# A change to a kernel

A Trainium2 kernel in Tile. Each change is traced through the code before it is run; then its result is given, and at the end why.

## The inputs

From the reference program:

~~~python
D_MODEL = 1024
BATCH = 1
SEQ = 4096
DEPTH = 1
A_DK = 128
A_DV = 128
A_HEADS = D_MODEL // (2 * A_DV)
CONV_K = 4
B_DK = 128
B_DV = 128
B_HEADS = D_MODEL // (2 * B_DV)
ROPE_BASE = 10000.0
CHUNK = 64
N_GROUPS = 8
EXPERTS_PER_GROUP = 8
N_EXPERTS = N_GROUPS * EXPERTS_PER_GROUP
TOP_K = 2
D_EXPERT = 256
EPS = 1e-6
A_QK = A_HEADS * A_DK
A_V = A_HEADS * A_DV
A_CONV = 2 * A_QK + A_V
B_QK = B_HEADS * B_DK
B_V = B_HEADS * B_DV
D_MIX = A_V + B_V
IN_SIZES = (A_QK, A_QK, A_V, A_V, A_HEADS, A_HEADS, B_QK, B_QK, B_V, B_V)
D_IN = sum(IN_SIZES)
kernel_name = "hybrid_deltanet_retention_hmoe"
_drawn_inputs = setup_inputs
def setup_inputs(seed: int = 0) -> dict:
    key = jax.random.key(seed)
    ks = jax.random.split(key, 20)
    f32 = jnp.float32
    def nrm(k, shape, scale):
        return jax.random.normal(k, shape, f32) * scale
    def gain(k, shape):
        return 1.0 + 0.02 * jax.random.normal(k, shape, f32)
    x = nrm(ks[0], (BATCH, SEQ, D_MODEL), 1.0)
    attn_norm = gain(ks[1], (DEPTH, D_MODEL))
    w_in = nrm(ks[2], (DEPTH, D_MODEL, D_IN), D_MODEL ** -0.5)
    conv_a = nrm(ks[3], (DEPTH, CONV_K, A_CONV), CONV_K ** -0.5)
    a_log = jnp.log(jax.random.uniform(ks[4], (DEPTH, A_HEADS), f32, 1.0, 16.0))
    dt = jnp.exp(jax.random.uniform(ks[5], (DEPTH, A_HEADS), f32, math.log(1e-3), math.log(1e-1)))
    dt_bias = dt + jnp.log(-jnp.expm1(-dt))
    norm_a = gain(ks[6], (DEPTH, A_DV))
    norm_b = gain(ks[7], (DEPTH, B_V))
    w_out = nrm(ks[8], (DEPTH, D_MIX, D_MODEL), D_MIX ** -0.5)
    ffn_norm = gain(ks[9], (DEPTH, D_MODEL))
    w_router_group = nrm(ks[10], (DEPTH, D_MODEL, N_GROUPS), D_MODEL ** -0.5)
    w_router_expert = nrm(ks[11], (DEPTH, D_MODEL, N_EXPERTS), D_MODEL ** -0.5)
    w_gate = nrm(ks[12], (DEPTH, N_EXPERTS, D_MODEL, D_EXPERT), D_MODEL ** -0.5)
    w_up = nrm(ks[13], (DEPTH, N_EXPERTS, D_MODEL, D_EXPERT), D_MODEL ** -0.5)
    w_down = nrm(ks[14], (DEPTH, N_EXPERTS, D_EXPERT, D_MODEL), D_EXPERT ** -0.5)
    final_norm = gain(ks[15], (D_MODEL,))
    return {"x": x, "attn_norm": attn_norm, "w_in": w_in, "conv_a": conv_a,
            "a_log": a_log, "dt_bias": dt_bias, "norm_a": norm_a, "norm_b": norm_b,
            "w_out": w_out, "ffn_norm": ffn_norm, "w_router_group": w_router_group,
            "w_router_expert": w_router_expert, "w_gate": w_gate, "w_up": w_up,
            "w_down": w_down, "final_norm": final_norm}
def setup_inputs(seed=0):
    import zlib
    import numpy as np
    out = dict(_drawn_inputs(seed))
    spreads = {}
    factors = {'norm_a': 14.963, 'norm_b': 15.061, 'final_norm': 8.196, 'ffn_norm': 5.98}
    for name, (base, spread) in spreads.items():
        noise = np.random.default_rng([zlib.crc32(name.encode()), seed]).standard_normal(out[name].shape)
        drawn = base * np.exp(spread * noise) if base else spread * noise
        out[name] = jnp.asarray(drawn.astype(out[name].dtype))
    for name, factor in factors.items():
        out[name] = (out[name] * factor).astype(out[name].dtype)
    return out
~~~

## The kernel

This version passes the check below. Parts that the changes do not touch are left out, as marked.

~~~python
import math
from contextlib import ExitStack
import numpy as np
import concourse.bass as bass
import concourse.tile as tile
from concourse import mybir
F32 = mybir.dt.float32
F32R = mybir.dt.float32r
BF = mybir.dt.bfloat16
I32 = mybir.dt.int32
AF = mybir.ActivationFunctionType
OP = mybir.AluOpType
PSUM = bass.MemoryType.PSUM
DRAM = bass.MemoryType.DRAM
P = 128
D = 1024
KC = D // P
T = 512
NT = T // P
EPS = 1e-6
# ... lines 21 to 24 left out
NEXP, NGRP, EPG, DE = 64, 8, 8, 256
LEVELS = (1, 2, 4, 8, 16, 32, 64)
C_ID, C_UT, C_ONE, C_NEG = 0, 128, 256, 384
# ... lines 28 to 31 left out
C_N = C_CB + 512
def constants(S):
    i = np.arange(P)
    J, I = np.meshgrid(i, i, indexing="ij")
# ... lines 36 to 54 left out
def rows(ap, off, pat):
    return bass.AP(tensor=ap.tensor, offset=ap.offset + off, ap=pat)
def mixer(tc, x, attn_norm, w_in, conv_a, a_log, dt_bias, norm_a, norm_b, cst, rope, mixed):
    nc = tc.nc
    S = x.shape[-2]
    DIN = w_in.shape[-1]
    with ExitStack() as ctx:
        cp = ctx.enter_context(tc.tile_pool(name="c", bufs=1))
        wp = ctx.enter_context(tc.tile_pool(name="w", bufs=2))
        xp = ctx.enter_context(tc.tile_pool(name="x", bufs=2))
        hp = ctx.enter_context(tc.tile_pool(name="h", bufs=1))
        gp = ctx.enter_context(tc.tile_pool(name="g", bufs=2))
        sp = ctx.enter_context(tc.tile_pool(name="s", bufs=2))
        pacc = ctx.enter_context(tc.tile_pool(name="pa", bufs=2, space=PSUM))
        ptr = ctx.enter_context(tc.tile_pool(name="pt", bufs=2, space=PSUM))
        psm = ctx.enter_context(tc.tile_pool(name="ps", bufs=4, space=PSUM))
        C = cp.tile([P, C_N], F32, name="cst")
        nc.sync.dma_start(C, cst)
        ident = C[:, C_ID:C_ID + P]
# ... lines 74 to 80 left out
        pp = ptr.tile([P, 512], F32, name="tr")
# ... lines 82 to 93 left out
        ex = cp.tile([P, 16], F32, name="ex")
# ... lines 95 to 102 left out
        hh = hp.tile([P, KC, T], F32R, name="hh")
        hl = hp.tile([P, KC, T], F32R, name="hl")
        def load_w(c0, n):
            wh = wp.tile([P, KC, 264], F32R, name="wh")
            wl = wp.tile([P, KC, 264], F32R, name="wl")
            for k in range(KC):
                if k % 4 == 0:
                    raw = wp.tile([P, 4, 264], F32, name="wraw")
                    nc.sync.dma_start(raw[:, :, :n], rows(w_in, c0 + k * P * DIN, [[DIN, P], [P * DIN, 4], [1, n]]))
                sc = pcol[:, 48 + k:49 + k]
# ... lines 113 to 118 left out
            a = pacc.tile([P, T], F32, name="acc")
# ... lines 120 to 127 left out
            a = pacc.tile([P, T], F32, name="acc")
# ... lines 129 to 134 left out
        def silu_gate(a, nrm, n):
            th = gp.tile([P, 256], F32, name="th", bufs=1)
# ... lines 137 to 141 left out
        def norm_out(po, e, gs, t0, col):
            ss = sp.tile([P, 2], F32, name="ss", bufs=4)
            jk = sp.tile([P, P], BF, name="jk", bufs=2)
# ... lines 145 to 165 left out
                    tr = ptr.tile([P, 4, P], F32, name="tr")
# ... lines 167 to 242 left out
def gdn_pair(tc, sb, pr, co, gs, qkv, vt, L):
    nc = tc.nc
    sp, gp, ptr, psm, ex, Sa = L["sp"], L["gp"], L["ptr"], L["psm"], L["ex"], L["Sa"]
    ident, neg, C, norm_out = L["ident"], L["neg"], L["C"], L["norm_out"]
    BETA, GC, NEGC, EGC, DEC, ELAST = range(6)
    t0 = sb * T
    col = lambda w, c, h: co[:, w, 4 * c + h:4 * c + h + 1]
# ... lines 250 to 254 left out
    jk = sp.tile([P, P], BF, name="jk", bufs=2)
    for i, h in enumerate(hs):
        tr = ptr.tile([P, NT, P], F32, name="tr")
# ... lines 258 to 262 left out
        tr = ptr.tile([P, NT, P], F32, name="tr")
# ... lines 264 to 276 left out
    at, qd, am = [], [], []
    for i, h in enumerate(hs):
        tr = ptr.tile([P, NT, P], F32, name="tr")
# ... lines 280 to 283 left out
        tr = ptr.tile([P, NT, P], F32, name="tr")
# ... lines 285 to 293 left out
        a_ = gp.tile([P, NT, P], F32, name="at")
# ... lines 295 to 308 left out
    X, U = [None, None], [None, None]
    idb = ident[:, None, :].to_broadcast([P, NT, P])
    for li, m in enumerate(LEVELS):
# ... lines 312 to 317 left out
        for i in range(2):
# ... lines 319 to 321 left out
                tr = ptr.tile([P, NT, P], F32, name="tr")
                for c in range(NT):
                    nc.tensor.transpose(tr[:, c], u[:, c], ident)
                xx = gp.tile([P, NT, P], F32, name="X")
# ... lines 326 to 331 left out
            ws = gp.tile([P, NT, P], F32, name="ws")
# ... lines 333 to 342 left out
    for c in range(NT):
# ... lines 344 to 361 left out
        for i, h in enumerate(hs):
            nc.tensor.matmul(pS[:, i], kd[:, i, c], y[:, i], start=True, stop=True)
        for i, h in enumerate(hs):
            nc.vector.scalar_tensor_tensor(Sa[:, h], Sa[:, h], col(ELAST, c, h), pS[:, i], op0=OP.mult, op1=OP.add)
        norm_out(po, tk[:, EQ, c::4], gs[c], t0 + c * P, 256 * pr)
def ret_pair(tc, sb, pr, L):
    nc = tc.nc
    sp, gp, ptr, psm, Sb = L["sp"], L["gp"], L["ptr"], L["psm"], L["Sb"]
    ident, utri, C, norm_out = L["ident"], L["utri"], L["C"], L["norm_out"]
    load_w, proj_n, silu_gate, rope, nrow = L["load_w"], L["proj_n"], L["silu_gate"], L["rope"], L["nrow"]
    t0 = sb * T
    hs = (2 * pr, 2 * pr + 1)
    rt = gp.tile([P, NT, 192], F32, name="rt")
    nc.sync.dma_start(rt, rows(rope, t0 * 192, [[192, P], [P * 192, NT], [1, 192]]))
    qk = []
    for c0 in (QB, KB):
        w = load_w(c0 + 256 * pr, 256)
        for i in range(NT):
            a = proj_n(w, i, 256)[:, :256].rearrange("p (h s d) -> p h s d", h=2, s=2)
            b = sp.tile([P, 2, 2, 64], F32, name="rb")
# ... lines 382 to 384 left out
            nc.vector.tensor_tensor(o.rearrange("p h s d -> p (h s) d"), a.rearrange("p h s d -> p (h s) d"),
                                    cos[:, None, :].to_broadcast([P, 4, 64]), op=OP.mult)
            for s in range(2):
                nc.vector.tensor_tensor(b[:, :, s], a[:, :, 1 - s], sin[:, s:s + 1].to_broadcast([P, 2, 64]), op=OP.mult)
            nc.gpsimd.tensor_tensor(o.rearrange("p h s d -> p (h s d)"), o.rearrange("p h s d -> p (h s d)"),
                                    b.rearrange("p h s d -> p (h s d)"), op=OP.add)
            qk.append(o.rearrange("p h s d -> p h (s d)"))
    vs = []
    w = load_w(VB + 256 * pr, 256)
    for i in range(NT):
        a = proj_n(w, i, 256)
        v = gp.tile([P, 2, P], F32, name="rv", bufs=5)
        for j, h in enumerate(hs):
            nc.scalar.activation(v[:, j], a[:, j * P:j * P + P], AF.Copy, scale=C[:, C_CV + h:C_CV + h + 1])
        vs.append(v)
    w = load_w(GB + 256 * pr, 256)
    gs = []
    for i in range(NT):
        a = proj_n(w, i, 256)
        gs.append(silu_gate(a, nrow[:, 128 + 256 * pr:384 + 256 * pr].rearrange("p (a b) -> p a b", a=1), 1))
    for c in range(NT):
        q, k = qk[c], qk[NT + c]
        tr = ptr.tile([P, 4, P], F32, name="tr")
        for j in range(2):
            nc.tensor.transpose(tr[:, j], q[:, j], ident)
            nc.tensor.transpose(tr[:, 2 + j], k[:, j], ident)
        qkt = gp.tile([P, 4, P], F32, name="qkt")
        nc.scalar.activation(qkt, tr, AF.Copy)
# ... lines 413 to 416 left out
        nc.vector.tensor_tensor(am, pA, utri[:, None, :].to_broadcast([P, 2, P]), op=OP.mult)
        po = psm.tile([P, 2, P], F32, name="sm")
        for j, h in enumerate(hs):
            nc.tensor.matmul(po[:, j], qkt[:, j], Sb[:, h], start=True, stop=False)
            nc.tensor.matmul(po[:, j], am[:, j], vs[c][:, j], start=False, stop=True)
        pS = psm.tile([P, 2, P], F32, name="sm")
        for j, h in enumerate(hs):
            nc.tensor.matmul(pS[:, j], k[:, j], vs[c][:, j], start=True, stop=True)
        s = Sb[:, hs[0]:hs[0] + 2]
        nc.vector.tensor_tensor(s, pS, s, op=OP.add)
# ... lines 427 to 439 stand in the diff
    c = np.zeros((P, C2_N), np.float32)
    c[:64, C2_LT:C2_LT + 64] = i[None, :64] < i[:64, None]
    c[:, C2_I64:C2_I64 + 64] = i[None, :64]
    c[:, C2_TH:C2_TH + 32] = 128.0 * i[None, :32]
    c[:, C2_REV:C2_REV + 8] = 8.0 - i[None, :8]
    c[:, C2_P] = i
# ... lines 446 to 453 stand in the diff
        self.hi, self.lo = hi, lo
def mm3(nc, out, pairs):
    n = len(pairs)
    for i, (a, b) in enumerate(pairs):
        nc.tensor.matmul(out, a.hi, b.hi, start=(i == 0), stop=False)
        nc.tensor.matmul(out, a.hi, b.lo, start=False, stop=False)
        nc.tensor.matmul(out, a.lo, b.hi, start=False, stop=(i == n - 1))
def post(tc, x, mixed, w_out, ffn_norm, wrg, wre, cst2, x1, tab, perm, info, out):
    nc = tc.nc
    S = x.shape[-2]
    with ExitStack() as ctx:
        cp = ctx.enter_context(tc.tile_pool(name="c1", bufs=1))
        wp = ctx.enter_context(tc.tile_pool(name="w1", bufs=2))
        ap = ctx.enter_context(tc.tile_pool(name="a1", bufs=2))
        sp = ctx.enter_context(tc.tile_pool(name="s1", bufs=2))
        pacc = ctx.enter_context(tc.tile_pool(name="pa1", bufs=3, space=PSUM))
        ptr = ctx.enter_context(tc.tile_pool(name="pt1", bufs=3, space=PSUM))
        psm = ctx.enter_context(tc.tile_pool(name="ps1", bufs=2, space=PSUM))
        C = cp.tile([P, C2_N], F32, name="cst2")
        nc.sync.dma_start(C, cst2)
        ident = C[:, C2_ID:C2_ID + P]
        usb = cp.tile([P, P], BF, name="usb")
        nc.vector.tensor_copy(usb, C[:, C2_US:C2_US + P])
        oneb = cp.tile([P, P], BF, name="oneb")
        nc.vector.tensor_copy(oneb, C[:, C2_ONE:C2_ONE + P])
        ex = cp.tile([P, 8], F32, name="ex")
        nc.gpsimd.memset(ex, -0.5)
        zt = cp.tile([P, 512], F32, name="zt")
        nc.gpsimd.memset(zt, 0.0)
        n = NEXP * (S + P) * 8 // (P * 512)
        nc.sync.dma_start(bass.AP(tensor=tab.tensor, offset=tab.offset, ap=[[n * 512, P], [512, n], [1, 512]]),
                                  zt[:, None, :].to_broadcast([P, n, 512]))
        n = S * D // (P * 512)
        nc.sync.dma_start(bass.AP(tensor=out.tensor, offset=out.offset, ap=[[n * 512, P], [512, n], [1, 512]]),
                          zt[:, None, :].to_broadcast([P, n, 512]))
        prow = cp.tile([8, P], F32, name="prow1")
        nc.sync.dma_start(prow, rows(ffn_norm, 0, [[P, 8], [1, P]]))
        pc = cp.tile([P, 8], F32, name="pcol1")
        pp = ptr.tile([P, 4, P], F32, name="tr")
        nc.tensor.transpose(pp[:, 0, :8], prow, ident[:8, :8])
        nc.vector.tensor_copy(pc, pp[:, 0, :8])
        wrr = cp.tile([P, KC, 72], F32, name="wrr")
        nc.sync.dma_start(wrr[:, :, 0:8], rows(wrg, 0, [[8, P], [P * 8, KC], [1, 8]]))
        nc.sync.dma_start(wrr[:, :, 8:72], rows(wre, 0, [[64, P], [P * 64, KC], [1, 64]]))
        wr = Split(cp.tile([P, KC, 72], F32R, name="wrh"), cp.tile([P, KC, 72], F32R, name="wrl"))
        for k in range(KC):
            nc.vector.tensor_scalar(wrr[:, k], wrr[:, k], pc[:, k:k + 1], None, op0=OP.mult)
        nc.scalar.activation(wr.hi, wrr, AF.Copy)
        nc.vector.tensor_tensor(wr.lo, wrr, wr.hi.bitcast(F32), op=OP.subtract)
        wo = Split(cp.tile([P, KC, D], F32R, name="woh"), cp.tile([P, KC, D], F32R, name="wol"))
        for k in range(KC):
            raw = wp.tile([P, D], F32, name="wraw1", bufs=3)
            nc.sync.dma_start(raw, rows(w_out, k * P * D, [[D, P], [1, D]]))
            nc.scalar.activation(wo.hi[:, k], raw, AF.Copy)
            nc.vector.tensor_tensor(wo.lo[:, k], raw, wo.hi[:, k].bitcast(F32), op=OP.subtract)
        oacc = cp.tile([P, 64], BF, name="oacc")
        nc.gpsimd.memset(oacc, 0.0)
        oaf = cp.tile([P, 64], F32, name="oaf")
        nc.gpsimd.memset(oaf, 0.0)
        rev = C[:, C2_REV:C2_REV + 8]
        def split_t(src, hi, lo, sl):
            for q in range(2):
                tr = ptr.tile([P, 4, P], F32, name="tr")
                for j in range(4):
                    nc.tensor.transpose(tr[:, j], src[:, (4 * q + j) * P:(4 * q + j + 1) * P], ident)
# ... lines 519 to 522 left out
        for sb in range(S // T):
            t0 = sb * T
            rst = sp.tile([P, 8], F32, name="rst")
            xT = Split(ap.tile([P, KC, T], F32R, name="xh", bufs=1), ap.tile([P, KC, T], F32R, name="xl", bufs=1))
# ... lines 527 to 534 left out
                    a = pacc.tile([P, T], F32, name="acc")
# ... lines 536 to 545 left out
            lp = pacc.tile([P, T], F32, name="acc")
# ... lines 547 to 549 left out
            tr = ptr.tile([P, 4, P], F32, name="tr")
            for i in range(NT):
                nc.tensor.transpose(tr[:, i, :72], lt[:, i * P:i * P + P], ident[:72, :72])
            L = sp.tile([P, NT, 72], F32, name="L")
# ... lines 554 to 556 left out
            def t4(n=None):
                cnt[0] += 1
                return sp.tile([P, NT] if n is None else [P, NT, n], F32, name=f"r{cnt[0]}")
# ... lines 560 to 577 left out
            gl = L[:, :, 0:8]
            gmx, gk, goh = first_max(gl)
# ... lines 580 to 591 left out
            nc.vector.tensor_tensor(p2, m2, m1, op=OP.subtract)
# ... lines 593 to 600 left out
            for e, kk in zip(E, (k1, k2)):
                nc.vector.scalar_tensor_tensor(e, gk, -8.0, kk, op0=OP.mult, op1=OP.subtract)
                nc.vector.tensor_scalar(e, e, 72.0, None, op0=OP.add)
            OH = []
            for oh in (oh1, oh2):
                o = sp.tile([P, NT, 8, 8], BF, name=f"OH{len(OH)}")
                nc.vector.tensor_tensor(o, goh[:, :, :, None].to_broadcast([P, NT, 8, 8]),
                                        oh[:, :, None, :].to_broadcast([P, NT, 8, 8]), op=OP.mult)
                OH.append(o.rearrange("p t g e -> p t (g e)"))
            ob = sp.tile([P, NT, 64], BF, name="ob")
# ... lines 611 to 618 left out
            for o, q in zip(OH, pos):
                tm = t4(64)
                nc.vector.tensor_tensor(tm, pf, o, op=OP.mult)
                nc.vector.tensor_reduce(q, tm, axis=AX, op=OP.add)
            osum = sp.tile([P, 64], F32, name="osum")
            nc.vector.tensor_reduce(osum, ob.rearrange("p t e -> p e t"), axis=AX, op=OP.add)
            nc.vector.tensor_add(oaf, oaf, osum)
            nc.vector.tensor_copy(oacc, oaf)
            R = sp.tile([P, 2, NT, 8], F32, name="R")
            nc.gpsimd.iota(R[:, 0, :, 0], pattern=[[P, NT]], base=t0, channel_multiplier=1,
                           allow_small_or_imprecise_dtypes=True)
            nc.gpsimd.iota(R[:, 1, :, 0], pattern=[[P, NT]], base=t0, channel_multiplier=1,
                           allow_small_or_imprecise_dtypes=True)
            nc.gpsimd.memset(R[:, :, :, 5:6], 1.0)
            nc.gpsimd.memset(R[:, :, :, 6:8], 0.0)
            di = sp.tile([P, 2, NT], I32, name="di")
            for j in range(2):
                nc.vector.tensor_copy(R[:, j, :, 1], E[1 - j])
                nc.vector.tensor_copy(R[:, j, :, 2], pos[1 - j])
                nc.vector.tensor_copy(R[:, j, :, 3], (w1, w2)[j])
                nc.vector.tensor_copy(R[:, j, :, 4], rst[:, 4:8])
                nc.vector.scalar_tensor_tensor(di[:, j], E[j], float(S + P), pos[j], op0=OP.mult, op1=OP.add)
            for j in range(2):
                for i in range(NT):
                    st = nc.gpsimd.indirect_dma_start(
                        out=tab, out_offset=bass.IndirectOffsetOnAxis(ap=di[:, j, i:i + 1], axis=0),
                        in_=R[:, j, i], in_offset=None)
                    for o in scat:
                        tc.declare_no_dep(st.ins, o.ins, reason="rows of other slots")
                    scat.append(st)
        cn = psm.tile([P, NT, 64], F32, name="pf")
        nc.tensor.matmul(cn[:, 0], oneb, oacc, start=True, stop=True)
        nc.tensor.matmul(cn[:64, 1, 0:2], oacc, oneb[:, 0:2], start=True, stop=True)
        cr = sp.tile([P, 64], F32, name="cr")
        nc.vector.tensor_copy(cr, cn[:, 0])
        q = sp.tile([64, 16], F32, name="q")
# ... lines 655 to 666 stand in the diff
        nc.vector.scalar_tensor_tensor(jk, oh, 1.0, C[:64, C2_CAP:C2_CAP + 64], op0=OP.mult, op1=OP.mult,
                                       accum_out=cc(4))
        nc.vector.scalar_tensor_tensor(cc(11), cc(4), 1.0 / 1024, cc(3), op0=OP.mult, op1=OP.add)
        pr = psm.tile([P, NT, 64], F32, name="pf")
        nc.tensor.matmul(pr[:, 0], C[:64, C2_P:C2_P + 1].to_broadcast([64, P]), oh, start=True, stop=True)
        nc.tensor.matmul(pr[:, 1], cc(11).to_broadcast([64, P]), ident[:64, :64], start=True, stop=True)
        pi = sp.tile([1, 64], I32, name="pi")
        nc.vector.tensor_copy(pi, pr[:1, 0])
        nc.sync.dma_start(perm, pi)
        rk = sp.tile([P, 64], F32, name="rk")
        nc.vector.tensor_copy(rk, pr[:, 1])
        nc.sync.dma_start(info[:, 0:64], rk)
        nc.vector.tensor_tensor(cc(5), cc(0), cc(4), op=OP.subtract)
        nc.vector.scalar_tensor_tensor(jk[:, :32], C[:64, C2_TH:C2_TH + 32], cc(5), C[:64, C2_ONE:C2_ONE + 32],
                                       op0=OP.is_lt, op1=OP.mult, accum_out=cc(6))
        pm = psm.tile([P, NT, 64], F32, name="pf")
        nc.tensor.matmul(pm[:64, 0, 0:2], C[:64, C2_US:C2_US + 64], cc(6).to_broadcast([64, 2]), start=True, stop=True)
        nc.tensor.matmul(pm[:, 0, 2:4], C[:64, C2_ONE:C2_ONE + P], cc(6).to_broadcast([64, 2]), start=True, stop=True)
        nc.vector.tensor_copy(cc(7), pm[:64, 0, 0:1])
        nc.vector.tensor_add(cc(8), cc(7), cc(6))
        io = sp.tile([64, 3, NOV], F32, name="io")
        nc.gpsimd.iota(io[:, 0], pattern=[[1, NOV]], base=0, channel_multiplier=0, allow_small_or_imprecise_dtypes=True)
        nc.vector.tensor_scalar(io[:, 1], io[:, 0], cc(7), None, op0=OP.is_ge)
        nc.vector.scalar_tensor_tensor(io[:, 1], io[:, 0], cc(8), io[:, 1], op0=OP.is_lt, op1=OP.mult)
        nc.vector.tensor_scalar(io[:, 2], io[:, 0], 128.0, cc(4), op0=OP.mult, op1=OP.add)
        nc.vector.tensor_scalar(cc(9), cc(7), 128.0, None, op0=OP.mult)
        nc.vector.tensor_scalar(io[:, 2], io[:, 2], cc(9), None, op0=OP.subtract)
        nc.vector.tensor_mul(io[:, 2], io[:, 2], io[:, 1])
        po = psm.tile([P, NT, 64], F32, name="pf")
        pof = po.rearrange("p a b -> p (a b)")
        nc.tensor.matmul(pof[:, 0:NOV], C[:64, C2_P:C2_P + 1].to_broadcast([64, P]), io[:, 1], start=True, stop=True)
        nc.tensor.matmul(pof[:, NOV:2 * NOV], C[:64, C2_ONE:C2_ONE + P], io[:, 2], start=True, stop=True)
        ov = sp.tile([P, 2 * NOV + 1], F32, name="ov")
        nc.vector.tensor_copy(ov[:, :2 * NOV], pof)
        nc.vector.tensor_copy(ov[:, 2 * NOV:], pm[:, 0, 2:3])
        nc.sync.dma_start(info[:, 64:64 + 2 * NOV + 1], ov)
def moe(tc, ffn_norm, w_gate, w_up, w_down, final_norm, cst2, x1, tab, perm, info, out):
    nc = tc.nc
    S = out.shape[-2]
# ... lines 706 to 720 stand in the diff
        nc.sync.dma_start(inf, info)
        C = cp.tile([P, C2_N], F32, name="cst2m")
        nc.sync.dma_start(C, cst2)
        ident = C[:, C2_ID:C2_ID + P]
        i64 = C[:, C2_I64:C2_I64 + 64]
        prow = cp.tile([8, P], F32, name="prow2")
        nc.sync.dma_start(prow, rows(ffn_norm, 0, [[P, 8], [1, P]]))
        pc = cp.tile([P, 8], F32, name="pcol2")
        pp = ptr.tile([P, 4, P], F32, name="tr")
        nc.tensor.transpose(pp[:, 0, :8], prow, ident[:8, :8])
        nc.vector.tensor_copy(pc, pp[:, 0, :8])
        fn = cp.tile([P, D], F32, name="fn")
        nc.sync.dma_start(fn, rows(final_norm, 0, [[0, P], [1, D]]))
        nc.vector.tensor_scalar(fn, fn, -1.0, None, op0=OP.add)
        ex = cp.tile([P, 1], F32, name="ex2")
        nc.gpsimd.memset(ex, -0.5)
# ... lines 737 to 779 stand in the diff
            nc.vector.tensor_reduce(v(0), lk, axis=mybir.AxisListType.X, op=OP.add)
            nc.vector.tensor_copy(ix[:, 2, :n], v(0))
            nc.vector.tensor_copy(v(5), ix[:, 2, :n])
            nc.vector.tensor_tensor(v(0), v(0), v(5), op=OP.subtract)
            nc.vector.scalar_tensor_tensor(v(1), v(0), 1024.0, w(2), op0=OP.mult, op1=OP.is_le)
            if loop:
                nc.vector.tensor_scalar(v(2), w(1), 100.0, 1000.0, op0=OP.mult, op1=OP.add)
                nc.vector.tensor_mul(v(1), v(1), v(2))
            else:
                nc.vector.tensor_scalar(v(1), v(1), 1000.0, None, op0=OP.mult)
            nc.vector.tensor_add(v(0), v(5), v(1))
            sec = v(SEC)
            nc.vector.tensor_tensor(sec, v(0), selfkey, op=OP.is_lt)
            nc.vector.tensor_mul(sec, sec, w(5))
# ... lines 794 to 897 stand in the diff
    with tc.tile_pool(name="dr", bufs=1, space=DRAM) as dp:
        mixed = mixed_in if mixed_in is not None else dp.tile([S, D], F32, name="mixed")
        x1 = dp.tile([S, D], F32, name="x1")
        tab = dp.tile([NEXP * (S + P), 8], F32, name="tab")
        perm = dp.tile([1, 64], I32, name="perm")
        info = dp.tile([P, 64 + 2 * NOV + 1], F32, name="info")
        if parts & 1:
            mixer(tc, x, attn_norm, w_in, conv_a, a_log, dt_bias, norm_a, norm_b, cst, rope, mixed)
        if parts & 2:
            post(tc, x, mixed, w_out, ffn_norm, wrg, wre, cst2, x1, tab, perm, info, out)
        if parts & 4:
            moe(tc, ffn_norm, w_gate, w_up, w_down, final_norm, cst2, x1, tab, perm, info, out)
_INS = ["x", "attn_norm", "w_in", "conv_a", "a_log", "dt_bias", "norm_a", "norm_b", "w_out", "ffn_norm",
        "w_router_group", "w_router_expert", "w_gate", "w_up", "w_down", "final_norm"]
def kernel(**inputs):
    import concourse.bacc as bacc
    from concourse.bass_utils import run_bass_kernel_spmd
    arrays = {n: np.ascontiguousarray(inputs[n]) for n in _INS}
    S = arrays["x"].shape[1]
    arrays["cst"], arrays["rope"] = constants(S)
# ... lines 918 to 922 left out
    out = nc.dram_tensor("out_0_dram", (1, S, D), F32, kind="ExternalOutput").ap()
# ... lines 924 to 927 left out
~~~

## The check

Each version is built for the chip and then run in the instruction-level simulator with its race detector on. The run must end, and the outputs must be finite and agree with the reference within bounds. A version can fail by a data race, a semaphore race, a deadlock, NaN or inf, wrong values, a read of memory that it has not written, or a refusal by the build. The simulator fills memory that was never written with NaN and refuses most reads of bytes that still belong to an earlier tile. Tile gives a tile its slot at its first write; tiles of one tag take their slots in the order in which the code first writes them, while other ready work may be reordered; a deadlock over slots is found when the kernel is built.

## Change 1, to the kernel above

~~~diff
--- before.py
+++ after.py
@@ -427,13 +427,14 @@
         cb = C[:, C_CB + hs[0] * P:C_CB + hs[0] * P + 256].rearrange("p (a b) -> p a b", a=2)
         nc.gpsimd.tensor_tensor(s, s, cb, op=OP.mult)
         norm_out(po, C[:, C_EF + hs[0]:C_EF + hs[0] + 2], gs[c], t0 + c * P, 512 + 256 * pr)
-C2_LT, C2_I64, C2_TH, C2_REV, C2_P, C2_US, C2_ONE, C2_ID, C2_KEY, C2_CAP, C2_N = (
-    0, 64, 128, 160, 168, 169, 297, 425, 553, 649, 713)
-SHALF = 32
+C2_LT, C2_I64, C2_TH, C2_REV, C2_P, C2_US, C2_ONE, C2_ID, C2_KEY, C2_CAP, C2_G, C2_GL, C2_GG, C2_N = (
+    0, 64, 128, 160, 168, 169, 297, 425, 553, 681, 745, 753, 761, 825)
 NOV = 128
-CAPS = ([256] * 2 + [224] * 2 + [208] * 2 + [192] * 5 + [176] * 3 + [160] * 8 + [144] * 10
-        + [128] * 13 + [112] * 10 + [96] * 6 + [80] * 3)
-ORDER = [r for p in zip(range(SHALF), range(SHALF, NEXP)) for r in p]
+HALF = NEXP // 2
+CAPS = [256, 232, 212, 196, 188, 180, 176, 168, 160, 156, 152, 148, 144, 140, 136, 134, 132, 130,
+        128, 128, 124, 120, 118, 116, 112, 108, 104, 100, 96, 92, 84, 76]
+ORDER = ([r for k in range(16) for r in (k, 16 + k)] + [r for k in range(16) for r in (16 + k, k)])
+NTILE = [1 + (CAPS[r] > P) for r in ORDER]
 def constants2():
     i = np.arange(P)
     J, I = np.meshgrid(i, i, indexing="ij")
@@ -446,8 +447,12 @@
     c[:, C2_US:C2_US + P] = I > J
     c[:, C2_ONE:C2_ONE + P] = 1.0
     c[:, C2_ID:C2_ID + P] = I == J
-    c[:, C2_KEY:C2_KEY + 96] = [i for i, r in enumerate(ORDER) for _ in range(2 if r < SHALF else 1)]
+    c[:, C2_KEY:C2_KEY + sum(NTILE)] = [i for i, n in enumerate(NTILE) for _ in range(n)]
     c[:, C2_CAP:C2_CAP + 64] = [CAPS[r] for r in ORDER]
+    g = np.arange(8)
+    c[:, C2_G:C2_G + 8] = i[:, None] // 8 == g
+    c[:, C2_GL:C2_GL + 8] = g < i[:, None] // 8
+    c[:, C2_GG:C2_GG + 64] = (g[None, :] < g[:, None]).ravel()
     return c
 class Split:
     def __init__(self, hi, lo):
@@ -655,12 +660,31 @@
         cc = lambda i: q[:, i:i + 1]
         nc.vector.tensor_copy(cc(0), cn[:64, 1, 0:1])
         jk = sp.tile([64, 64], F32, name="jk1")
-        nc.vector.scalar_tensor_tensor(jk, cr[:64], cc(0), C[:64, C2_ONE:C2_ONE + 64], op0=OP.is_gt, op1=OP.mult,
-                                       accum_out=cc(1))
-        nc.vector.scalar_tensor_tensor(jk, cr[:64], cc(0), C[:64, C2_LT:C2_LT + 64], op0=OP.is_equal, op1=OP.mult,
-                                       accum_out=cc(2))
-        nc.vector.tensor_add(cc(3), cc(1), cc(2))
-        nc.vector.tensor_scalar(cc(10), cc(3), SHALF - 0.5, -(NEXP - 1.0), op0=OP.is_gt, op1=OP.mult)
+        gr = sp.tile([64, 4, 8], F32, name="gr")
+        gi = sp.tile([64, 8], I32, name="gi")
+        gt, gk, gh = gr[:, 0], gr[:, 1], gr[:, 2]
+        nc.vector.tensor_reduce(gt, cr[:64].rearrange("p (g e) -> p g e", g=8), axis=mybir.AxisListType.X, op=OP.add)
+        gq = sp.tile([64, 2, 8, 8], F32, name="gq")
+        row = gt[:, None, :].to_broadcast([64, 8, 8])
+        col = gt[:, :, None].to_broadcast([64, 8, 8])
+        nc.vector.tensor_tensor(gq[:, 0], row, col, op=OP.is_gt)
+        nc.vector.tensor_tensor(gq[:, 1], row, col, op=OP.is_equal)
+        nc.vector.tensor_tensor(gq[:, 1], gq[:, 1], C[:64, C2_GG:C2_GG + 64].rearrange("p (a b) -> p a b", a=8), op=OP.mult)
+        nc.vector.tensor_tensor(gq[:, 0], gq[:, 0], gq[:, 1], op=OP.add)
+        nc.vector.tensor_reduce(gk, gq[:, 0], axis=mybir.AxisListType.X, op=OP.add)
+        nc.vector.tensor_scalar(gi, gk, 0.5, 0.25, op0=OP.mult, op1=OP.add)
+        nc.vector.tensor_copy(gk, gi)
+        nc.vector.tensor_scalar(gi, gk, 0.5, -0.25, op0=OP.mult, op1=OP.add)
+        nc.vector.tensor_copy(gh, gi)
+        nc.vector.scalar_tensor_tensor(gk, gh, -2.0, gk, op0=OP.mult, op1=OP.add)
+        nc.vector.scalar_tensor_tensor(gt, gk, 1.0, C[:64, C2_G:C2_G + 8], op0=OP.mult, op1=OP.mult, accum_out=cc(12))
+        nc.vector.scalar_tensor_tensor(jk, cr[:64], cc(0), C[:64, C2_LT:C2_LT + 64], op0=OP.is_equal, op1=OP.mult)
+        nc.vector.scalar_tensor_tensor(jk, cr[:64], cc(0), jk, op0=OP.is_gt, op1=OP.add)
+        nc.vector.scalar_tensor_tensor(jk.rearrange("p (g e) -> p g e", g=8), gk[:, :, None].to_broadcast([64, 8, 8]),
+                                       cc(12), jk.rearrange("p (g e) -> p g e", g=8), op0=OP.is_equal, op1=OP.mult,
+                                       accum_out=cc(3))
+        nc.vector.tensor_scalar(cc(10), cc(3), HALF / 2 - 0.5, -float(NEXP), op0=OP.is_gt, op1=OP.mult)
+        nc.vector.scalar_tensor_tensor(cc(10), cc(10), HALF + 1.0, cc(12), op0=OP.add, op1=OP.mult)
         nc.vector.scalar_tensor_tensor(cc(3), cc(3), 2.0, cc(10), op0=OP.mult, op1=OP.add)
         oh = sp.tile([64, 64], F32, name="oh")
         nc.vector.tensor_scalar(oh, C[:64, C2_I64:C2_I64 + 64], cc(3), None, op0=OP.is_equal)
@@ -706,15 +730,15 @@
     TS = S + P
     orow = bass.AP(tensor=out.tensor, offset=out.offset, ap=[[D, S], [1, D]])
     BIG = 16384.0
+    NX, NGU, NDN = 11, 4, 2
     with ExitStack() as ctx:
         cp = ctx.enter_context(tc.tile_pool(name="c2", bufs=1))
         wp = ctx.enter_context(tc.tile_pool(name="w2", bufs=2))
         ap = ctx.enter_context(tc.tile_pool(name="a2", bufs=2))
         sp = ctx.enter_context(tc.tile_pool(name="s2", bufs=2))
         pacc = ctx.enter_context(tc.tile_pool(name="pa2", bufs=2, space=PSUM))
-        py = ctx.enter_context(tc.tile_pool(name="py2", bufs=4, space=PSUM))
+        py = ctx.enter_context(tc.tile_pool(name="py2", bufs=2, space=PSUM))
         ptr = ctx.enter_context(tc.tile_pool(name="pt2", bufs=2, space=PSUM))
-        ctx.enter_context(tc.manual_schedule(engines={mybir.EngineType.SP}))
         pm = cp.tile([1, 64], I32, name="pm")
         nc.sync.dma_start(pm, perm)
         inf = cp.tile([P, 64 + 2 * NOV + 1], F32, name="inf")
@@ -737,43 +761,40 @@
         rk = inf[:, 0:64]
         ovi = cp.tile([1, 2 * NOV + 1], I32, name="ovi")
         nc.vector.tensor_copy(ovi, inf[:1, 64:])
-        xgs = [cp.tile([P, D], F32, name=f"xg{i}") for i in range(5)]
+        xgs = [cp.tile([P, D], F32, name=f"xg{i}") for i in range(NX)]
         for t in xgs:
             nc.gpsimd.memset(t, 0.0)
         def expert(e):
             return nc.sync.value_load(e, min_val=0, max_val=NEXP - 1)
-        def weights(e):
-            ws = []
-            for j in range(3):
-                raw = wp.tile([P, 4, T], F32, name="raw", bufs=4)
+        class Weights:
+            def __init__(self, e):
+                self.e, self.reg, self.gu, self.raw, self.dn = e, None, [None, None], None, None
+            def index(self):
+                if self.reg is None:
+                    self.reg = expert(self.e)
+                return bass.ds(self.reg, 1)
+            def fetch(self, j):
                 if j < 2:
+                    self.gu[j] = r = wp.tile([P, 4, T], F32, name="gu", bufs=NGU)
                     for s, w in ((0, w_gate), (1, w_up)):
-                        src = w[0, bass.ds(e, 1), j * T:j * T + T, :].rearrange("a (k p) d -> p (a k) d", p=P)
-                        nc.sync.dma_start(raw[:, :, s * DE:s * DE + DE], src)
+                        src = w[0, self.index(), j * T:j * T + T, :].rearrange("a (k p) d -> p (a k) d", p=P)
+                        nc.sync.dma_start(r[:, :, s * DE:s * DE + DE], src)
                 else:
-                    raw = raw.rearrange("p (a b) d -> p a (b d)", a=2)
-                    nc.sync.dma_start(raw, w_down[0, bass.ds(e, 1)].rearrange("a (k p) d -> p (a k) d", p=P))
-                shp = [P, 4, T] if j < 2 else [P, 2, D]
-                w = Split(wp.tile(shp, F32R, name="wh2", bufs=5), wp.tile(shp, F32R, name="wl2", bufs=5))
-                if j < 2:
-                    for k in range(4):
-                        sc = pc[:, 4 * j + k:4 * j + k + 1]
-                        nc.scalar.activation(w.hi[:, k], raw[:, k], AF.Copy, scale=sc)
-                        nc.vector.scalar_tensor_tensor(w.lo[:, k], raw[:, k], sc, w.hi[:, k].bitcast(F32),
-                                                       op0=OP.mult, op1=OP.subtract)
-                else:
-                    for k in range(2):
-                        nc.scalar.activation(w.hi[:, k], raw[:, k], AF.Copy)
-                        nc.gpsimd.tensor_tensor(w.lo[:, k], raw[:, k], w.hi[:, k].bitcast(F32), op=OP.subtract)
-                ws.append(w)
-            return ws
-        SEC, IVAL, HR, CW = 1, 2, 3, 4
+                    self.raw = wp.tile([P, 2, D], F32, name="dn", bufs=NDN)
+                    nc.sync.dma_start(self.raw, w_down[0, self.index()].rearrange("a (k p) d -> p (a k) d", p=P))
+            def split(self):
+                self.dn = Split(wp.tile([P, 2, D], F32R, name="dh"), wp.tile([P, 2, D], F32R, name="dl"))
+                for k in range(2):
+                    nc.scalar.activation(self.dn.hi[:, k], self.raw[:, k], AF.Copy)
+                    nc.vector.tensor_tensor(self.dn.lo[:, k], self.raw[:, k], self.dn.hi[:, k].bitcast(F32),
+                                            op=OP.subtract)
+        SEC, RST, WT = 1, 3, 4
         def meta(M, n, selfkey, loop):
-            f = sp.tile([P, 6, 12], F32, name="mf")
-            ix = sp.tile([P, 3, 12], I32, name="mi")
+            f = sp.tile([P, 6, 16], F32, name="mf")
+            ix = sp.tile([P, 3, 16], I32, name="mi")
             v = lambda i: f[:, i, :n]
-            w = lambda i: M[:, :, i]
-            lk = sp.tile([P, 12, 64], F32, name="lk", bufs=1)[:, :n]
+            w = lambda i: M[:, :n, i]
+            lk = sp.tile([P, 16, 64], F32, name="lk", bufs=1)[:, :n]
             nc.vector.tensor_tensor(lk, i64[:, None, :].to_broadcast([P, n, 64]),
                                     w(1)[:, :, None].to_broadcast([P, n, 64]), op=OP.is_equal)
             nc.vector.tensor_tensor(lk, lk, rk[:, None, :].to_broadcast([P, n, 64]), op=OP.mult)
@@ -794,104 +815,209 @@
             for j, m in ((0, w(5)), (1, sec)):
                 nc.vector.scalar_tensor_tensor(v(5), m, -BIG, w(0), op0=OP.mult, op1=OP.add)
                 nc.vector.tensor_scalar(ix[:, j, :n], v(5), BIG, None, op0=OP.add)
-            nc.vector.tensor_scalar(v(HR), w(4), 0.5, None, op0=OP.mult)
-            nc.vector.tensor_tensor(v(CW), v(HR), w(4), op=OP.mult)
-            nc.vector.tensor_mul(v(CW), v(CW), w(3))
+            nc.vector.tensor_copy(v(RST), w(4))
+            nc.vector.tensor_scalar(v(WT), w(3), 0.5, None, op0=OP.mult)
             return f, ix
-        done = []
+        done, gathers = [], []
         def free_of(ins, others, why):
             for o in others:
                 tc.declare_no_dep(ins, o, reason=why)
-        def tile_(ws, f, ix, n, xg, R, same):
-            col = lambda i: f[:, i, n:n + 1]
-            idx = lambda i: bass.IndirectOffsetOnAxis(ap=ix[:R, i, n:n + 1], axis=0)
-            nc.gpsimd.indirect_dma_start(out=xg[:R], out_offset=None, in_=x1, in_offset=idx(0),
-                                         bounds_check=S - 1, oob_is_err=False)
-            xT = Split(ap.tile([P, KC, P], F32R, name="gh"), ap.tile([P, KC, P], F32R, name="gl"))
-            for q in range(2):
-                tr = ptr.tile([P, 4, P], F32, name="tr")
-                for j in range(4):
-                    nc.tensor.transpose(tr[:, j], xg[:, (4 * q + j) * P:(4 * q + j + 1) * P], ident)
-                s = (slice(None), slice(4 * q, 4 * q + 4))
-                nc.scalar.activation(xT.hi[s], tr, AF.Copy)
-                nc.vector.tensor_tensor(xT.lo[s], tr, xT.hi[s].bitcast(F32), op=OP.subtract)
-            gy = nc.gpsimd.indirect_dma_start(out=xg[:R], out_offset=None, in_=orow, in_offset=idx(1),
-                                              bounds_check=S - 1, oob_is_err=False)
-            free_of(gy.ins, same, "an expert's tokens are distinct")
-            a = pacc.tile([P, T], F32, name="acc")
-            mm3(nc, a, [(Split(xT.hi[:, k], xT.lo[:, k]),
-                         Split(ws[k // 4].hi[:, k % 4], ws[k // 4].lo[:, k % 4])) for k in range(KC)])
-            th = ap.tile([P, DE], F32, name="th2")
-            nc.scalar.activation(th, a[:, :DE], AF.Tanh, scale=col(HR))
-            nc.vector.scalar_tensor_tensor(th, th, 1.0, a[:, :DE], op0=OP.add, op1=OP.mult)
-            nc.vector.scalar_tensor_tensor(th, a[:, DE:], col(CW), th, op0=OP.mult, op1=OP.mult)
-            tr = ptr.tile([P, 4, P], F32, name="tr")
-            for j in range(2):
-                nc.tensor.transpose(tr[:, j], th[:, j * P:j * P + P], ident)
-            hT = Split(ap.tile([P, 2, P], F32R, name="hth"), ap.tile([P, 2, P], F32R, name="htl"))
-            nc.scalar.activation(hT.hi, tr[:, :2], AF.Copy)
-            nc.vector.tensor_tensor(hT.lo, tr[:, :2], hT.hi.bitcast(F32), op=OP.subtract)
-            for h in range(2):
-                y = py.tile([P, T], F32, name="y")
-                s = slice(h * T, h * T + T)
-                mm3(nc, y, [(Split(hT.hi[:, k], hT.lo[:, k]), Split(ws[2].hi[:, k, s], ws[2].lo[:, k, s]))
-                            for k in range(2)])
-                nc.vector.tensor_tensor(xg[:, s], y, xg[:, s], op=OP.add)
-            ss = sp.tile([P, 2], F32, name="ss2", bufs=4)
-            g = ap.tile([P, D], F32, name="g", bufs=2)
-            nc.scalar.activation(g, xg, AF.Square, accum_out=ss[:, 0:1])
-            nc.vector.tensor_scalar(ss[:, 0:1], ss[:, 0:1], 1.0 / D, EPS, op0=OP.mult, op1=OP.add)
-            nc.gpsimd.tensor_tensor(ss[:, 1:2], ss[:, 0:1], ex, op=OP.pow)
-            nc.vector.tensor_scalar(ss[:, 1:2], ss[:, 1:2], -1.0, col(SEC), op0=OP.add, op1=OP.mult)
-            nc.vector.tensor_scalar(ss[:, 1:2], ss[:, 1:2], 1.0, None, op0=OP.add)
-            g = ap.tile([P, D], F32, name="g", bufs=2)
-            nc.scalar.activation(g, fn, AF.Copy, scale=col(SEC), bias=1.0)
-            nc.vector.scalar_tensor_tensor(xg, xg, ss[:, 1:2], g, op0=OP.mult, op1=OP.mult)
-            so = nc.gpsimd.indirect_dma_start(out=orow, out_offset=idx(0), in_=xg[:R], in_offset=None,
-                                              bounds_check=S - 1, oob_is_err=False)
-            free_of(so.ins, [i for p in done for i in p], "rows of other tokens, or gathered above")
-            done.append((gy.ins, so.ins))
-            return so.ins
+        class Rows:
+            def __init__(self, place, fx, n, xg, R):
+                self.place, (self.f, self.ix), self.n, self.xg, self.R = place, fx, n, xg, R
+                self.G = -(-R // 16) * 16
+            def col(self, i):
+                return self.f[:, i, self.n:self.n + 1]
+            def idx(self, i):
+                return bass.IndirectOffsetOnAxis(ap=self.ix[:self.G, i, self.n:self.n + 1], axis=0)
+            def gather(self):
+                nc.gpsimd.indirect_dma_start(out=self.xg[:self.G], out_offset=None, in_=x1, in_offset=self.idx(0),
+                                             bounds_check=S - 1, oob_is_err=False)
+            def scale(self):
+                self.xs = ap.tile([P, D], F32, name="xs", bufs=4)
+                nc.scalar.activation(self.xs, self.xg, AF.Copy, scale=self.col(RST))
+            def turn(self, xT, o):
+                R = self.R
+                for q in range(2):
+                    tr = ptr.tile([P, 4, P], F32, name="tr")
+                    for j in range(4):
+                        nc.tensor.transpose(tr[:, j, :R], self.xs[:R, (4 * q + j) * P:(4 * q + j + 1) * P],
+                                            ident[:R, :R])
+                    nc.vector.tensor_tensor(xT[:, 4 * q:4 * q + 4, o:o + R], tr[:, :, :R],
+                                            pc[:, 4 * q:4 * q + 4, None].to_broadcast([P, 4, R]), op=OP.mult)
+            def down(self, w, h, o):
+                R, self.y = self.R, []
+                for c in range(2):
+                    y = py.tile([P, T], F32, name="y")
+                    s = slice(c * T, c * T + T)
+                    mm3(nc, y[:R], [(Split(h.hi[:, k, o:o + R], h.lo[:, k, o:o + R]),
+                                     Split(w.hi[:, k, s], w.lo[:, k, s])) for k in range(2)])
+                    self.y.append(y)
+            def gather_y(self):
+                gy = nc.gpsimd.indirect_dma_start(out=self.xg[:self.G], out_offset=None, in_=orow,
+                                                  in_offset=self.idx(1), bounds_check=S - 1, oob_is_err=False)
+                gathers.append(gy.ins)
+                free_of(gy.ins, [so for e, so in done if e >= self.place - 1],
+                        "neighbours in the order share no token")
+            def add(self):
+                R = self.R
+                for c in range(2):
+                    s = slice(c * T, c * T + T)
+                    nc.vector.scalar_tensor_tensor(self.xg[:R, s], self.y[c][:R], self.f[:R, WT, self.n:self.n + 1],
+                                                   self.xg[:R, s], op0=OP.mult, op1=OP.add)
+            def square(self):
+                self.ss = sp.tile([P, 2], F32, name="ss2", bufs=4)
+                j = ap.tile([P, D], BF, name="jx2", bufs=1)
+                nc.scalar.activation(j, self.xg, AF.Square, accum_out=self.ss[:, 0:1])
+            def rms(self):
+                ss = self.ss
+                nc.vector.tensor_scalar(ss[:, 0:1], ss[:, 0:1], 1.0 / D, EPS, op0=OP.mult, op1=OP.add)
+                nc.gpsimd.tensor_tensor(ss[:, 1:2], ss[:, 0:1], ex, op=OP.pow)
+            def gain(self):
+                self.g = ap.tile([P, D], F32, name="g")
+                nc.scalar.activation(self.g, fn, AF.Copy, scale=self.col(SEC), bias=1.0)
+            def norm(self):
+                ss = self.ss
+                nc.vector.tensor_scalar(ss[:, 1:2], ss[:, 1:2], -1.0, self.col(SEC), op0=OP.add, op1=OP.mult)
+                nc.vector.tensor_scalar(ss[:, 1:2], ss[:, 1:2], 1.0, None, op0=OP.add)
+                nc.vector.scalar_tensor_tensor(self.xg, self.xg, ss[:, 1:2], self.g, op0=OP.mult, op1=OP.mult)
+            def scatter(self):
+                so = nc.gpsimd.indirect_dma_start(out=orow, out_offset=self.idx(0), in_=self.xg[:self.G],
+                                                  in_offset=None, bounds_check=S - 1, oob_is_err=False)
+                free_of(so.ins, gathers + [i for _, i in done], "rows of other tokens, or gathered before")
+                done.append((self.place, so.ins))
+        class Expert:
+            def __init__(self, w, tiles):
+                self.w, self.tiles = w, tiles
+                self.R = sum(t.R for t in tiles)
+            def each(self, f):
+                for t in self.tiles:
+                    getattr(t, f)()
+            def turn(self):
+                self.xT = ap.tile([P, KC, 2 * P], F32, name="xT")
+                for i, t in enumerate(self.tiles):
+                    t.turn(self.xT, i * P)
+            def up(self):
+                R = self.R
+                self.g = pacc.tile([P, 2, 2 * P], F32, name="g")
+                self.u = pacc.tile([P, 2, 2 * P], F32, name="u")
+                for b in range(4):
+                    for k in range(KC):
+                        nc.tensor.matmul((self.g, self.u)[b // 2][:, b % 2, :R],
+                                         self.w.gu[k // 4][:, k % 4, b * P:b * P + P], self.xT[:, k, :R],
+                                         start=(k == 0), stop=(k == KC - 1))
+            def silu(self):
+                R = self.R
+                g, u = self.g[:, :, :R], self.u[:, :, :R]
+                h = ap.tile([P, 2, 2 * P], F32, name="h")[:, :, :R]
+                hi, lo = (ap.tile([P, 2, 2 * P], F32R, name=n)[:, :, :R] for n in ("hh", "hl"))
+                nc.scalar.activation(h, g, AF.Tanh, scale=0.5)
+                nc.vector.scalar_tensor_tensor(h, h, 1.0, g, op0=OP.add, op1=OP.mult)
+                nc.vector.tensor_tensor(h, h, u, op=OP.mult)
+                nc.scalar.activation(hi, h, AF.Copy)
+                nc.vector.tensor_tensor(lo, h, hi.bitcast(F32), op=OP.subtract)
+                self.h = Split(hi, lo)
+            def down(self):
+                for i, t in enumerate(self.tiles):
+                    t.down(self.w.dn, self.h, i * P)
         G = 8
         tabe = tab.rearrange("(e s) w -> e s w", e=NEXP)
+        first = np.cumsum([0] + NTILE)
         def table(i0):
-            M = sp.tile([P, 12, 8], F32, name="M")
-            n = 0
+            M = sp.tile([P, 16, 8], F32, name="M")
             for i in range(i0, i0 + G):
-                k = 2 if ORDER[i] < SHALF else 1
-                e = expert(pm[0:1, i:i + 1])
-                src = tabe[bass.ds(e, 1), 0:k * P, :].rearrange("e (s p) w -> p (e s) w", p=P)
+                n, k = int(first[i] - first[i0]), NTILE[i]
+                src = tabe[bass.ds(expert(pm[0:1, i:i + 1]), 1), 0:k * P, :].rearrange("e (s p) w -> p (e s) w", p=P)
                 nc.sync.dma_start(M[:, n:n + k], src)
-                n += k
-            key = C[:, C2_KEY + i0 * 3 // 2:C2_KEY + i0 * 3 // 2 + 12]
-            return meta(M, 12, key, False)
-        nxt = table(0)
-        t = 0
-        for i in range(NEXP):
-            if i % G == 0:
-                f, ix = nxt
-                n = 0
-            ws = weights(expert(pm[0:1, i:i + 1]))
-            if i % G == 2 and i + G < NEXP:
-                nxt = table(i - 2 + G)
-            same, R = [], CAPS[ORDER[i]]
-            while R > 0:
-                same.append(tile_(ws, f, ix, n, xgs[t % len(xgs)], min(R, P), same))
-                R -= P
-                n += 1
-                t += 1
+            n = int(first[i0 + G] - first[i0])
+            key = C[:, C2_KEY + int(first[i0]):C2_KEY + int(first[i0]) + n]
+            return lambda: meta(M, n, key, False)
+        with tc.manual_schedule():
+            W = [Weights(pm[0:1, e:e + 1]) for e in range(NEXP)]
+            gq = [(e, j) for e in range(NEXP) for j in range(2)]
+            dq = list(range(NEXP))
+            def fetch_gu(e):
+                while gq and 2 * gq[0][0] + gq[0][1] <= 2 * e + NGU + 1:
+                    n, j = gq.pop(0)
+                    W[n].fetch(j)
+            def fetch_dn(e):
+                while dq and dq[0] <= e + NDN:
+                    W[dq.pop(0)].fetch(2)
+            X, tb, pend = [], {}, {}
+            def new(e):
+                if e < NEXP:
+                    if e % G == 0:
+                        tb[e // G] = pend[e // G]()
+                    ts = []
+                    for i in range(NTILE[e]):
+                        t = int(first[e]) + i
+                        ts.append(Rows(e, tb[e // G], t - int(first[e - e % G]), xgs[t % NX],
+                                       min(P, CAPS[ORDER[e]] - i * P)))
+                    X.append(Expert(W[e], ts))
+                    X[e].each("gather")
+            pend[0] = table(0)
+            fetch_gu(-1)
+            fetch_dn(-1)
+            for e in (0, 1, 2):
+                new(e)
+            for e in (0, 1):
+                X[e].each("scale")
+            X[0].turn()
+            for e in range(NEXP + 2):
+                c, n, m, p, q = (X[i] if 0 <= i < len(X) else None for i in (e, e + 1, e + 2, e - 1, e - 2))
+                if e % G == 3 and e + 5 < NEXP:
+                    pend[(e + 5) // G] = table(e + 5)
+                if p:
+                    p.each("gather_y")
+                new(e + 3)
+                if n:
+                    n.turn()
+                if c:
+                    c.up()
+                    fetch_gu(e)
+                if q:
+                    for t in q.tiles:
+                        t.add()
+                        t.square()
+                        t.rms()
+                        t.gain()
+                    for t in q.tiles:
+                        t.norm()
+                        t.scatter()
+                if c:
+                    c.w.split()
+                    fetch_dn(e)
+                if m:
+                    m.each("scale")
+                if c:
+                    c.silu()
+                if p:
+                    p.down()
         K = nc.values_load(ovi[0:1, 2 * NOV:2 * NOV + 1], min_val=0, max_val=NOV)
         with tc.For_i(0, K, 1) as j:
-            e = expert(ovi[0:1, bass.ds(j, 1)])
+            w = Weights(ovi[0:1, bass.ds(j, 1)])
+            w.index()
             o = nc.sync.value_load(ovi[0:1, bass.ds(j + NOV, 1)], min_val=0, max_val=S - 1)
-            M = sp.tile([P, 12, 8], F32, name="M")
-            nc.sync.dma_start(M[:, 0], tab[bass.ds(e * TS + o, P), :])
+            M = sp.tile([P, 16, 8], F32, name="M")
+            nc.sync.dma_start(M[:, 0], tab[bass.ds(w.reg * TS + o, P), :])
             sk = sp.tile([P, 2], F32, name="sk")
             nc.sync.dma_start(sk[:, 0:1], info[:, bass.ds(j + 64, 1)])
             nc.vector.tensor_scalar(sk[:, 1:2], sk[:, 0:1], 100.0, 1000.0, op0=OP.mult, op1=OP.add)
-            f, ix = meta(M[:, :1], 1, sk[:, 1:2], True)
+            fx = meta(M, 1, sk[:, 1:2], True)
             done.clear()
-            tile_(weights(e), f, ix, 0, xgs[0], P, [])
+            gathers.clear()
+            for i in range(3):
+                w.fetch(i)
+            w.split()
+            x = Expert(w, [Rows(NEXP + 2, fx, 0, xgs[0], P)])
+            for f in ("gather", "scale"):
+                x.each(f)
+            x.turn()
+            x.up()
+            x.silu()
+            x.down()
+            for f in ("gather_y", "add", "square", "rms", "gain", "norm", "scatter"):
+                x.each(f)
 def body(tc, x, attn_norm, w_in, conv_a, a_log, dt_bias, norm_a, norm_b, w_out, ffn_norm, wrg, wre,
          w_gate, w_up, w_down, final_norm, cst, rope, cst2, out, parts=7, mixed_in=None):
     S = x.shape[-2]
~~~

### Trace

1. The diff in order.
 - Constants: `CAPS` becomes 32 entries, `ORDER` is redefined and `NTILE` is new. `C2_KEY` is widened to columns 553..680, and `C2_G`, `C2_GL`, `C2_GG` are added.
 - `post`: group ranks in `gr`, `gi`, `gq`, then a class bit in `cc(12)` and a place in `cc(3)`.
 - `moe` pools: `py2` goes from bufs 4 to 2. The `manual_schedule(engines={SP})` over the whole body goes, and `with tc.manual_schedule():` now wraps the expert loop.
 - Weights: tags `gu` (4), `dn` (2), `dh`/`dl` (2).
 - `meta`: widths go from 12 to 16.
 - `Rows`, `Expert`: SBUF tags `xs`, `xT`, `h`, `hh`, `hl`, `g`, `jx2`, `ss2`; PSUM tags `g`, `u`, `y`, `tr`.
 - A software-pipelined loop over `range(NEXP + 2)`, then the overflow loop on the same classes.

2. Place arithmetic. `cc(10)` is (-64·[rank>15.5] + 33)·class.
 - Class 0 gives place 2r. Class 1 gives 2r+33 for r<16 and 2r-31 for r≥16, so 1..31 for r=16..31.
 - `ORDER` has 0,16,1,17,...,15,31, then 16,0,17,1,...; place 1 holds 16, place 32 holds 16 and place 33 holds 0.
 - The formulas match, and the classes alternate by parity.

3. Class bit. Does the conversion to I32 give a balanced bit? With rounding to nearest, rank·0.5+0.25 gives 0,1,1,2,2,3,3,4. The second conversion gives 0,0,1,1,2 for 0..4. The parities are 0,1,1,0,0,1,1,0, four groups each. The Trainium skill does not state the rounding. Truncation would break the balance, but the 0.25 offsets fit rounding.

4. Widths. `CAPS` exceeds 128 for ranks 0..17, so 36 places have two tiles and `sum(NTILE)` is 100, inside the 128 key columns. Places 0..7 carry ranks 0,16,1,17,2,18,3,19: six doubles, 14 tiles. Places 8..15 carry ranks 4..7 and 20..23: 12 tiles. The limit of 16 in `M`, `mf`, `mi`, `lk` holds.

5. PSUM total in `moe`. Tags `g` and `u` are [P,2,256] F32, 2 KiB, one bank each, two buffers: 4 banks. `y` takes 2 and `tr` takes 2. The sum is 8, which the Trainium skill's PSUM page gives as the whole memory. Space fits exactly and leaves `y` at two slots.

6. Accumulation in `up`. Within one bank of `g`, the b=0 group ends before b=1 starts, so the second `start` clears bits of a finished group only. It closes.

7. DRAM ordering. `gather_y` of place e-1 is issued before the scatter of e-2, and the later scatter is freed from it.
 - Tokens pick both experts in one group (`goh` multiplies both one-hots), and neighbours are of different classes, so no row is shared.
 - The scatter of place e-3 was traced one trip earlier and is not freed from that gather, since `e >= self.place - 1` is false. Closed.

8. Rows beyond R. `G` rounds 130-128=2 up to 16, so the scatter writes 16 rows while `add` covers 2. If an expert holds more than its capacity, rows 2..15 are valid tokens that the overflow loop serves as well. When the other expert came earlier, `sec` is 1 and the row would be normalised early. This bites only if the data overflow such a capacity; the printed lines cannot give the counts.

9. `y` slots, the pool that shrank. `down` per tile:
 `for c in range(2): y = py.tile([P, T], F32, name="y")`, then `mm3(nc, y[:R], ...)`, and `self.y.append(y)`.
 The only readers are in `add`: `self.y[c][:R]`. How many are written before any is read?
 - Place 0 has rank 0, cap 256, two tiles.
 - In trip e=1, `p` is X[0] and `p.down()` is the last statement. Tile 0 writes y#0 and y#1; tile 1 writes y#2 and y#3.
 - X[0] is `q` only in trip e=2, where `t.add()` is called.
 - Four `y` tiles are thus wanted with two slots. y#2 takes y#0's slot and waits for its release, after `add` of tile 0.

10. Could DVE reach that `add` while TensorE waits? The block stands under `with tc.manual_schedule():` with no engine set, where the old call named only SP. Read as every engine keeping written order, the queues run as follows.
 - TensorE: ..., `up` of X[1], y#0, y#1, then y#2 (waits for `add` of tile 0), y#3, then in trip 2 the transposes of `n.turn()` for X[3].
 - DVE in trip 2: `n.turn()` comes before the `q` block. Its `nc.vector.tensor_tensor(xT[...], tr[...], ...)` reads transposes that stand behind y#2 on TensorE.
 - `add` of tile 0 stands behind that instruction on DVE.
 The cycle is y#2 → `add` of tile 0 → `turn` multiply → transpose → y#2. The skill's PSUM page calls the ScalarE and VectorE queues strict FIFO and has matmuls start in program order, so the engines do not break it.

11. Would a single-tile expert escape? Place 5 (rank 18, cap 128) writes two `y` and reads them next trip, before the next `down` in DVE order, so two slots suffice there. Place 0 is met first, and 36 places have the four-tile form. The overflow loop uses one tile and would be safe.

12. Other tags.
 - `gu`: `fetch_gu(-1)` loads while 2n+j ≤ 3, four tiles; `fetch_gu(0)` follows `up` of place 0. Fits.
 - `dn`: `fetch_dn(-1)` loads places 0 and 1; `fetch_dn(0)` follows `split` of place 0. Fits.
 - `xs`: places 0 and 1 take four, and place 2's first `scale` comes after both `turn` calls. Fits.
 - `xgs`: places 0..3 have eight tiles; in trip 1 place 4 takes t=8 and t=9. In trip 2 place 5 takes t=10 before place 0 is scattered. In trip 3 place 6 takes t=11, which is slot 0, after place 0's scatter in trip 2. Fits.
 - SBUF `g` (bufs 2): two `gain` calls precede the two `norm` calls. Fits.
 Only `y` is over-subscribed.

13. Weighing. The `y` cycle follows from written order and two slots on place 0, whatever the data, and should be met when slots are assigned at build. The rounded-row scatter depends on counts and comes later. The remaining doubt is whether the argument-less manual schedule really fixes TensorE and DVE order; its contrast with `engines={SP}` points that way. The expected failure is a deadlock over the `y` slots.

Verdict before the run: it deadlocks (chance of passing: 12 in 100).

### Result

The version deadlocked.

~~~text
DeadlockException: Deadlock detected!
Tile y_32288 (needed by I-32289, InstMatmult from kernel.py::463) is waiting for a slot of tag 'y' (without tag= or offset=, a tile's tag is its name) of pool 'py2' (bufs=2); all of that tag's slots are held by y_32274, y_32281.
Tile gu_32370 (needed by I-32380, InstDMACopy from kernel.py::781) is waiting for a slot of tag 'gu' (without tag= or offset=, a tile's tag is its name) of pool 'w2' (bufs=4); all of that tag's slots are held by gu_32133, gu_32145, gu_32239, gu_32251.
If the tiles on a line above must be live at the same time, raise bufs= for their tag or give some of them another tag.
  line 1050, in kernel: with tile.TileContext(nc) as tc:
~~~

## Trying a fix

Steps 9 and 10 found it: y_32288 is the third `y` tile of a two-tile expert, while y_32274 and y_32281 hold both `py2` slots until the next trip's `add`. The blocked TensorE queue also keeps gu_32370 waiting. Four slots are needed; one `pacc` buffer frees the banks.

~~~diff
--- before.py
+++ after.py
@@ -737,6 +737,6 @@
         ap = ctx.enter_context(tc.tile_pool(name="a2", bufs=2))
         sp = ctx.enter_context(tc.tile_pool(name="s2", bufs=2))
-        pacc = ctx.enter_context(tc.tile_pool(name="pa2", bufs=2, space=PSUM))
-        py = ctx.enter_context(tc.tile_pool(name="py2", bufs=2, space=PSUM))
+        pacc = ctx.enter_context(tc.tile_pool(name="pa2", bufs=1, space=PSUM))
+        py = ctx.enter_context(tc.tile_pool(name="py2", bufs=4, space=PSUM))
         ptr = ctx.enter_context(tc.tile_pool(name="pt2", bufs=2, space=PSUM))
         pm = cp.tile([1, 64], I32, name="pm")
~~~

Four `y` slots hold both tiles of a place until `add`, which precedes the next `down`. `g` and `u` with one buffer each are read by `silu` before the next trip's `up`, so no new cycle arises. PSUM stays at 2+4+2 = 8 banks. Every other rotation reuses slots after their last use in written order. The deadlock hid the rows between R and `G`, the freed DMA orders and the class rounding, none yet proven by a run. Chance of passing: 66 in 100.

The patched version passed the check.

The run confirms that four `y` slots end the deadlock; the patched version was not run on a chip. The patch cures the fault. "one `pacc` buffer frees the banks" means one each for `g` and `u`, two banks in all. It gives up their double buffering: the next `up` now waits for `silu`. Reading each tile's `y` right after that tile's `down` should break the cycle too. The pass does not show whether any count reaches the rows between R and `G`.

## Why change 1 failed

The deciding rule has two parts. The printed pool and loop give the slots and the four `y` written before a read. That each engine keeps the written order inside `tc.manual_schedule()` is stated by neither the message nor the code; it is inferred from the deadlock. Before the change `py2` had four buffers, `tile_` read each `y` right after its `mm3`, and the manual schedule named SP alone.

On a chip. The build stops while the instructions are being ordered, so no program exists and nothing reaches a chip.

The trace in hindsight. Steps 9 and 10 decided it, and they hold. Step 12 calls `gu` fitting; the message lists a `gu` wait, but the patched version keeps `NGU` at 4 and the same fetches, so that wait follows from the `y` cycle.

The deadlock supports the assumption in step 10 that `manual_schedule()` without arguments fixes the order on TensorE and the vector engine. The pass fits it but does not test it, since with four slots no `y` waits for a later trip's `add`. Step 3 assumed rounding to nearest; the patched version keeps those lines and meets the check. Step 8's rounded-row scatter, which depends on token counts, is a possible second fault that the patched version also has; its pass does not show whether any count reaches it.

To carry over. When a software-pipelined loop under a manual schedule moves a tile's reader into a later trip, count the tiles of that tag written before the first read at the largest trip. If they exceed `bufs`, check whether the releasing read stands behind work that needs the blocked engine.
